# A change to a kernel

A Trainium2 kernel in raw Bass. Each change is traced through the code before it is run; then its result is given, and at the end why.

## The inputs

From the reference program:

~~~python
D_MODEL = 1024
BATCH = 1
SEQ = 256
DEPTH = 1
DEC_BATCH = 1
DEC_SEQ = 2048
PAST_LEN = 128
N_ATTN_HEADS = 4
QK_DIM = 64
V_DIM = 2 * QK_DIM
ATTN_WIDTH = N_ATTN_HEADS * V_DIM
QK_WIDTH = N_ATTN_HEADS * 2 * QK_DIM
N_FOURIER_GROUPS = 4
FOURIER_GROUP_DIM = 128
FOURIER_WIDTH = N_FOURIER_GROUPS * FOURIER_GROUP_DIM
MIX_WIDTH = ATTN_WIDTH + FOURIER_WIDTH
IN_WIDTH = 2 * QK_WIDTH + ATTN_WIDTH + FOURIER_WIDTH
D_FF = -(-8 * D_MODEL // (3 * 256)) * 256
ROPE_THETA = 10000.0
Q_BLOCK = 128
LN_EPS = 1e-5
ALPHA = (2 * DEPTH) ** 0.25
BETA = (8 * DEPTH) ** -0.25
N_MOD = 6
kernel_name = 'hymba_fnet_diffattn_deepnorm_encoder'
_drawn_inputs = setup_inputs
def setup_inputs(seed: int = 0) -> dict:
    key = jax.random.key(seed)
    ks = jax.random.split(key, 24)
    nrm = lambda k, shape, s: jax.random.normal(k, shape, jnp.float32) * s
    w_in = nrm(ks[4], (DEPTH, D_MODEL, IN_WIDTH), D_MODEL ** -0.5)
    v_scale = jnp.concatenate([jnp.ones((2 * QK_WIDTH,), jnp.float32),
                               jnp.full((ATTN_WIDTH,), BETA, jnp.float32),
                               jnp.ones((FOURIER_WIDTH,), jnp.float32)])
    w_in = w_in * v_scale
    return {
        'x_prompt': nrm(ks[0], (BATCH, SEQ, D_MODEL), 1.0),
        'x_sample': nrm(ks[1], (DEC_BATCH, DEC_SEQ, D_MODEL), 1.0),
        'c_prompt': nrm(ks[2], (BATCH, D_MODEL), 1.0),
        'c_sample': nrm(ks[3], (DEC_BATCH, D_MODEL), 1.0),
        'w_ada': nrm(ks[5], (DEPTH, D_MODEL, N_MOD * D_MODEL), 0.1 * D_MODEL ** -0.5),
        'b_ada': nrm(ks[6], (DEPTH, N_MOD * D_MODEL), 0.01),
        'w_in': w_in,
        'lambda_q1': nrm(ks[7], (DEPTH, QK_DIM), 0.1),
        'lambda_k1': nrm(ks[8], (DEPTH, QK_DIM), 0.1),
        'lambda_q2': nrm(ks[9], (DEPTH, QK_DIM), 0.1),
        'lambda_k2': nrm(ks[10], (DEPTH, QK_DIM), 0.1),
        'subln_g': 1.0 + nrm(ks[11], (DEPTH, V_DIM), 0.02),
        'w_fourier': nrm(ks[12], (DEPTH, N_FOURIER_GROUPS, FOURIER_GROUP_DIM, FOURIER_GROUP_DIM), FOURIER_GROUP_DIM ** -0.5),
        'w_out': nrm(ks[13], (DEPTH, MIX_WIDTH, D_MODEL), BETA * MIX_WIDTH ** -0.5),
        'ln1_g': 1.0 + nrm(ks[14], (DEPTH, D_MODEL), 0.02),
        'ln1_b': nrm(ks[15], (DEPTH, D_MODEL), 0.02),
        'w_gate': nrm(ks[16], (DEPTH, D_MODEL, D_FF), BETA * D_MODEL ** -0.5),
        'w_up': nrm(ks[17], (DEPTH, D_MODEL, D_FF), BETA * D_MODEL ** -0.5),
        'w_down': nrm(ks[18], (DEPTH, D_FF, D_MODEL), BETA * D_FF ** -0.5),
        'ln2_g': 1.0 + nrm(ks[19], (DEPTH, D_MODEL), 0.02),
        'ln2_b': nrm(ks[20], (DEPTH, D_MODEL), 0.02),
    }
def setup_inputs(seed=0):
    import zlib
    import numpy as np
    out = dict(_drawn_inputs(seed))
    spreads = {}
    factors = {'lambda_q1': 31.712,
     'lambda_k1': 49.64,
     'lambda_q2': 24.467,
     'lambda_k2': 38.392,
     'subln_g': 61.69,
     'ln1_g': 23.651,
     'ln1_b': 23.459,
     'ln2_g': 23.545,
     'ln2_b': 24.214,
     'w_gate': 4.852,
     'w_up': 4.733,
     'w_down': 4.731}
    for name, (base, spread) in spreads.items():
        noise = np.random.default_rng([zlib.crc32(name.encode()), seed]).standard_normal(out[name].shape)
        drawn = base * np.exp(spread * noise) if base else spread * noise
        out[name] = __import__('jax').numpy.asarray(drawn.astype(out[name].dtype))
    for name, factor in factors.items():
        out[name] = (out[name] * factor).astype(out[name].dtype)
    return out
~~~

## The kernel

This version passes the check below. Parts that the changes do not touch are left out, as marked.

~~~python
from contextlib import ExitStack
import math
import concourse.bass as bass
from concourse import mybir
F32 = mybir.dt.float32
F32R = mybir.dt.float32r
ALU = mybir.AluOpType
ACT = mybir.ActivationFunctionType
AX_X = mybir.AxisListType.X
P = 128
D = 1024
KD = D // P
PROMPT, SAMPLE = 256, 2048
PT, ST = PROMPT // P, SAMPLE // P
NT = PT + ST
HEADS, QK, MAPS = 4, 64, 2
# ... lines 17 to 20 left out
FT = FF // P
# ... lines 22 to 25 left out
BLOCK_TILES = 6
# ... lines 27 to 36 left out
    def sem(self, name):
        self.sems.append(self.nc.alloc_semaphore(f"{self.tag}_{name}"))
        return self.sems[-1]
# ... lines 40 to 65 left out
def w_in_piece(n):
    return n % KD, slice(n // KD * 512, (n // KD + 1) * 512)
LATER = (SH2 * D, SC2 * D, G1 * D, G2 * D)
def project(nc, keep, x, cT, w_ada, b_ada, lam_in, mod_rows, w_in, w_hi, rope, qs_d, ks_d, v_d, up_d, fold_d, b0_d, mid_d, q_landed, k_first, stored):
    with ExitStack() as ctx:
# ... lines 71 to 75 left out
        h_hi, h_lo = s.sb("h_hi", [P, 2, KD, P], F32R), s.sb("h_lo", [P, 2, KD, P], F32R)
# ... lines 77 to 103 left out
        cols = qk_tp[:, 0, 0, 0:4 * KD].rearrange("p (n r) -> p n r", r=2)
# ... lines 105 to 114 left out
        h_done, hhi_done, hlo_done = s.sem("h_done"), s.sem("hhi_done"), s.sem("hlo_done")
# ... lines 116 to 130 left out
        ORDER = list(range(PT, NT)) + list(range(PT))
# ... lines 132 to 141 left out
        def _(sp):
            def load_ada(u):
# ... lines 144 to 148 left out
                rows = slice(u % 2 * (D // 2), (u % 2 + 1) * (D // 2))
# ... lines 150 to 156 left out
            def load_attention():
                sp.wait_ge(qk_stored, 64 * ST)
                sp.wait_ge(chunk_done[0], NT)
                for i in range(4):
                    for part in range(2):
                        at = 4 * (i // 2) + i % 2 * 2
                        keys = slice(PROMPT + i % 2 * D, PROMPT + (i % 2 + 1) * D)
# ... lines 164 to 167 left out
            def store_qk(t):
                sp.wait_ge(qklo_done, t + 1)
                cols = slice(ORDER[t] * P, (ORDER[t] + 1) * P)
                for n, dram in ((0, qs_d), (1, ks_d)):
                    for part, tile in ((0, qk_hi), (1, qk_lo)):
                        sp.dma_start(dram[:, part].rearrange("h m c t -> (m c) h t")[:, :, cols],
# ... lines 174 to 187 left out
            def piece(n):
                if n >= NARROW + 8:
                    sp.wait_ge(w_lo_done, n - 7)
                elif n >= NARROW + 4:
                    sp.wait_ge(ada_w_used, KD)
                elif n >= 4:
                    sp.wait_ge(w_lo_done, n - 3)
                k, at = w_in_piece(n)
                place, landed, _ = raw_piece(n)
                sp.dma_start(place, w_in[k * P:(k + 1) * P, at]).then_inc(landed, 16)
# ... lines 198 to 253 left out
        def _(act):
            def split_h(t):
                act.wait_ge(h_done, t + 1)
                if t >= 2:
                    act.wait_ge(chunk_done[3], t - 1)
                nc.scalar.activation(h_hi[:, t % 2, :, :], h_raw[:], ACT.Copy).then_inc(hhi_done, 1)
# ... lines 260 to 264 left out
            def split_w(n):
                k, at = w_in_piece(n)
                place, landed, use = raw_piece(n)
                act.wait_ge(landed, 16 * use)
                nc.scalar.activation(w_hi[:, k, at], place, ACT.Copy).then_inc(w_hi_done, 1)
# ... lines 270 to 274 left out
            nc.scalar.activation(h_hi[:, 0, 0:KD // 2, :], h_raw[:, 0:KD // 2, :], ACT.Copy).then_inc(hhi_half, 1)
            act.wait_ge(h_done, 1)
            nc.scalar.activation(h_hi[:, 0, KD // 2:, :], h_raw[:, KD // 2:, :], ACT.Copy).then_inc(hhi_done, 1)
            for n in range(10, SPLIT_AHEAD):
                split_w(n)
            for t in range(NT):
                if t + 1 < NT:
                    split_h(t + 1)
# ... lines 283 to 297 left out
        def _(pool):
# ... lines 299 to 301 left out
            def split_l(t):
                pool.wait_ge(hhi_done, t + 1)
                if t >= 2:
                    pool.wait_ge(chunk_done[3], t - 1)
                nc.gpsimd.tensor_tensor(h_lo[:, t % 2, :, :], h_raw[:], h_hi[:, t % 2, :, :].bitcast(F32),
                                        ALU.subtract).then_inc(hlo_done, 1)
            def differences(k):
# ... lines 309 to 313 left out
                nc.gpsimd.tensor_tensor(pair[:, 1::2, :], u[:, 0::2, :], u[:, 1::2, :], ALU.subtract).then_inc(minus_done, 1)
            def fold_odd(k):
                pool.wait_ge(minus_done, k + 1)
                pool.wait_ge(plus_done, k + 1)
                nc.gpsimd.tensor_tensor(u[:, 2, :], pair[:, 1, :], pair[:, 3, :], ALU.subtract)
# ... lines 319 to 332 left out
            nc.gpsimd.tensor_tensor(h_lo[:, 0, 0:KD // 2, :], h_raw[:, 0:KD // 2, :], h_hi[:, 0, 0:KD // 2, :].bitcast(F32),
                                    ALU.subtract).then_inc(hlo_half, 1)
            pool.wait_ge(hhi_done, 1)
            nc.gpsimd.tensor_tensor(h_lo[:, 0, KD // 2:, :], h_raw[:, KD // 2:, :], h_hi[:, 0, KD // 2:, :].bitcast(F32),
                                    ALU.subtract).then_inc(hlo_done, 1)
# ... lines 338 to 352 left out
        def _(pe):
# ... lines 354 to 362 left out
            def products(c, k, slot):
                cols = slice(c * 512, (c + 1) * 512)
                nc.tensor.matmul(acc[:, c, :], h_hi[:, slot, k, :], w_hi[:, k, cols], start=(k == 0), stop=False)
                nc.tensor.matmul(acc[:, c, :], h_hi[:, slot, k, :], w_lo[:, k, cols], start=False, stop=False)
                return nc.tensor.matmul(acc[:, c, :], h_lo[:, slot, k, :], w_hi[:, k, cols], start=False,
# ... lines 368 to 402 left out
            for n in range(2 * KD):
                m = nc.tensor.transpose(cols[:, n, :], rows[:, n * P:(n + 1) * P], keep["ident"][0:2, 0:2])
            m.then_inc(cols_done, 1)
            pe.wait_ge(hlo_half, 1)
            for t in range(NT):
# ... lines 408 to 411 left out
                for c in range(4):
                    if t and c < 2:
                        pe.wait_ge(turned_done, 2 * t + c - 1)
                    elif t:
# ... lines 416 to 436 left out
        def _(dve):
            half = QK // 2
            def norm(t):
# ... lines 440 to 448 left out
                nc.vector.tensor_scalar(x_in[:, slot, :], x_in[:, slot, :], mv[:, slot, 0:1], mv[:, slot, 3:4],
                                        ALU.subtract, ALU.mult).then_inc(xn_done, 1)
# ... lines 451 to 461 left out
            def rotate(t, c):
# ... lines 463 to 466 left out
                src = acc[:, c, :].rearrange("p (m d) -> p m d", d=QK)
# ... lines 468 to 471 left out
                nc.vector.tensor_tensor(direct, src, table(0, 0, QK), ALU.mult)
                nc.vector.tensor_tensor(cross[:, :, 0:half], src[:, :, half:QK], table(1, 0, half), ALU.mult)
                nc.vector.tensor_tensor(cross[:, :, half:QK], src[:, :, 0:half], table(1, half, QK),
                                        ALU.mult).then_inc(turned_done, 1)
            def split_qk(t):
                dve.wait_ge(qkhi_done, t + 1)
                nc.vector.tensor_tensor(qk_lo[:], qk_tp[:], qk_hi[:].bitcast(F32), ALU.subtract).then_inc(qklo_done, 1)
            def fold_even(k):
# ... lines 480 to 486 left out
                nc.vector.tensor_tensor(u[:, 1, :], pair[:, 0, :], pair[:, 2, :], ALU.subtract).then_inc(even_done, 1)
# ... lines 488 to 502 left out
            def take_sums(n):
                dve.wait_ge(sums_done, n + 1)
                at = slice(4 * (n % 2), 4 * (n % 2) + 4)
# ... lines 506 to 510 left out
            def split_w(n):
                k, at = w_in_piece(n)
                dve.wait_ge(w_hi_done, n + 1)
                nc.vector.tensor_tensor(w_lo[:, k, at], raw_piece(n)[0], w_hi[:, k, at].bitcast(F32),
                                        ALU.subtract).then_inc(w_lo_done, 1)
# ... lines 516 to 523 left out
            def take_cols():
                dve.wait_ge(cols_done, 1)
                for n in range(2):
                    nc.vector.tensor_scalar(keep["mod"][:, n * KD:(n + 1) * KD, :], cols[:, n * KD:(n + 1) * KD, :],
# ... lines 528 to 537 left out
            nc.vector.tensor_tensor(lam_s[:, 4:5], lam_s[:, 3:4], lam_s[:, 2:3], ALU.subtract)
# ... lines 539 to 613 left out
def ring_order():
    place = {}
    for N in range(LAST_STEP):
        C = N - 2
        for g in range(4):
            for m in quads_with(turned_in, N) if g == 1 else ():
                place["y", m] = len(place)
            for m in quads_with(lambda m: turned_in(m) + 2, N) if g == 3 else ():
                place["z", m] = len(place)
            if 0 <= C < STEPS and g < w_items(C):
                place[C, g] = len(place)
    return place
# ... lines 626 to 629 left out
def load_queries(sp, w_hi, qs_d, m, landed):
    head, pair = divmod(m, ST // 2)
    cols = slice(PROMPT + pair * 2 * P, PROMPT + (pair + 1) * 2 * P)
    for form in range(2):
        for part in range(2):
            rows = slice((part ^ form) * QK, (part ^ form) * QK + QK)
            i = 4 * (m % 2) + 2 * form
            sp.dma_start(w_hi[rows, i:i + MAPS, 512:768].bitcast(F32),
                         qs_d[head, part].rearrange("m c t -> c m t")[:, :, cols]).then_inc(landed[m % 2], 16)
def attention(nc, keep, w_hi, q_landed, k_first, left, qs_d, ks_d, v_d, att_d, ahead, up_d, tab_p, w_f, chan):
    with ExitStack() as ctx:
        s = Scope(nc, ctx, "att")
        SC = QK ** -0.5
        HALF = ST // 2 * P
        place = ring_order()
# ... lines 645 to 702 left out
        def _(sp):
# ... lines 704 to 718 left out
            def load_prompt():
                sp.wait_ge(s_done, half_place(ST * 3, 0, 0))
                for part in range(2):
                    for form in range(2):
                        rows = slice((part ^ form) * QK, (part ^ form) * QK + QK)
# ... lines 724 to 731 left out
            for part in range(2):
                rows = slice(part * QK, (part + 1) * QK)
                for mp in range(MAPS):
                    sp.dma_start(k_p[rows, mp].bitcast(F32), ks_d[:, part, mp].rearrange("h c t -> c h t")[:, :, 0:PROMPT]).then_inc(p_landed, 16)
            for N in range(LAST_STEP + 1):
# ... lines 737 to 753 left out
                for m in quads_with(lambda m: turned_in(m) + 3, N):
                    sp.wait_ge(*split_of(m))
                    for part, tile in ((0, f_hi), (1, f_lo)):
                        src = tile[:, m % 2, :].bitcast(F32)
                        if is_prompt(last_of(m)):
                            i = 2 * (last_of(m) - SAMPLE_STEPS)
                            sp.dma_start(att_d[part, i:i + 2].rearrange("h c t -> c h t")[:, :, 0:PROMPT],
                                         src.rearrange("p (h t) -> p h t", h=2)).then_inc(stored[m % 2], 16)
                        else:
                            head, quarter = divmod(m, ST // 4)
                            cols = slice(PROMPT + quarter * 512, PROMPT + (quarter + 1) * 512)
                            sp.dma_start(att_d[part, head][:, cols], src).then_inc(stored[m % 2], 16)
# ... lines 766 to 769 left out
        def _(pe):
            def scores(N, mp, h):
# ... lines 772 to 774 left out
                if is_prompt(N):
                    if N == SAMPLE_STEPS and mp == 0:
                        pe.wait_ge(p_landed, 16 * 12)
                    for i in range(2):
                        head = 2 * (N - SAMPLE_STEPS) + i
                        for t in range(PT):
                            tokens = slice(t * P, (t + 1) * P)
# ... lines 782 to 784 left out
                else:
# ... lines 786 to 792 left out
                    tokens = slice(N % 2 * P, (N % 2 + 1) * P)
# ... lines 794 to 799 left out
            def turn(key, tiles):
                if place[key]:
                    pe.wait_ge(ring_read, place[key])
# ... lines 803 to 811 left out
            def sum_values(m, chunk):
                if chunk == 0:
                    N = last_of(m)
                    pe.wait_ge(ring_read, place[N, w_items(N) - 1] + 1)
# ... lines 816 to 819 left out
                    elif m % (ST // 4) == 0:
                        head = m // (ST // 4)
                        pe.wait_ge(v_landed[head % 2], 16 * (head // 2 + 1))
                if is_prompt(last_of(m)):
                    i, t = divmod(chunk, PT)
# ... lines 825 to 851 left out
        def _(act):
            def take(key):
                act.wait_ge(ring_full, place[key] + 1)
            def store_weights(C, item):
# ... lines 856 to 859 left out
                if is_prompt(C):
                    dst = w_p[:, m % 2, 2 * item:2 * item + 2, :].rearrange("p k (t q) -> p t k q", t=PT)
                    src = ring[:].rearrange("p (t k) q -> p t k q", t=PT)
                else:
                    dst = w[:, m % 2, 4 * item:4 * item + 4, C % 4 * P:(C % 4 + 1) * P]
                    src = ring[:]
                nc.scalar.activation(dst, src, ACT.Copy).then_inc(ring_read, 1)
            def exponential(N, mp, h):
# ... lines 868 to 873 left out
                if is_prompt(N):
                    act.wait_ge(bound_done, quad_of(N) - 1)
                    for i in range(4):
                        cols = slice(i * PROMPT, (i + 1) * PROMPT)
                        m = nc.scalar.activation(e[:, cols], sc[:, x % 3, cols], ACT.Exp, bias=bias[:, i:i + 1], scale=SC,
# ... lines 879 to 883 left out
            for N in range(LAST_STEP):
                C = N - 2
                for g in range(4):
                    for m in quads_with(turned_in, N) if g == 0 else ():
                        act.wait_ge(sum_done, m + 1)
                        if m >= 2:
                            act.wait_ge(ring_full, place["y", m - 2] + 1)
# ... lines 891 to 907 left out
        def _(pool):
# ... lines 909 to 920 left out
            def squares(m):
                pool.wait_ge(ring_read, place["y", m] + 1)
# ... lines 923 to 925 left out
            def rescale(m):
# ... lines 927 to 932 left out
                if m >= 2:
                    pool.wait_ge(ring_full, place["z", m - 2] + 1)
                nc.gpsimd.tensor_tensor(z[:, slot], y[:, slot], rstd[:, slot].unsqueeze(2).to_broadcast([P, 4, P]),
                                        ALU.mult).then_inc(zs_done, 1)
            def split_out(m):
                pool.wait_ge(ring_read, place["z", m] + 1)
# ... lines 939 to 942 left out
                nc.gpsimd.tensor_tensor(f_lo[:, m % 2, :], f_raw[:, m % 2, :], f_hi[:, m % 2, :].bitcast(F32),
                                        ALU.subtract).then_inc(flo_done, 1)
# ... lines 945 to 956 left out
        def _(dve):
# ... lines 958 to 994 left out
            def weigh(B, half):
                if is_prompt(B):
                    parts = [(slice(i * PROMPT, (i + 1) * PROMPT), i) for i in (2 * half, 2 * half + 1)]
                else:
                    parts = [(slice(half * HALF, (half + 1) * HALF), 0)]
                for cols, i in parts:
                    m = nc.vector.scalar_tensor_tensor(e0[:, B % 3, cols], e1[:, B % 2, cols], ratio[:, B % 2, i:i + 1],
                                                       e0[:, B % 3, cols], ALU.mult, ALU.add)
                m.then_inc((w_done, w2_done)[half], 1)
            def variance(m):
                slot = m % 2
                if is_late(m):
                    dve.wait_ge(ring_read, place["y", m] + 1)
# ... lines 1008 to 1020 left out
            def split_out(m):
                dve.wait_ge(ring_read, place["z", m] + 1)
# ... lines 1023 to 1025 left out
                nc.vector.tensor_tensor(f_lo[:, m % 2, :], f_raw[:, m % 2, :], f_hi[:, m % 2, :].bitcast(F32),
                                        ALU.subtract).then_inc(flo_late, 1)
# ... lines 1028 to 1052 left out
OPERANDS = 7
H_B11, H_T2, H_T3, H_B21, H_T4, H_T1, H_B22 = range(OPERANDS)
CHUNKS = PT + 4 * 4
PROMPT_SET = -1
def chunk_place(i):
    return (PROMPT_SET, i) if i < PT else divmod(i - PT, 4)
# ... lines 1059 to 1062 left out
def fourier_to_end(nc, keep, ahead, x, fold_d, b0_d, mid_d, up_d, tab_p, tab_s, signs, att_d, w_out, mod_rows, ln1_g, ln1_b, x1_d, h7_d,
                   total_d, w_gu, w_dn, ln2_g, ln2_b, y):
    with ExitStack() as ctx:
# ... lines 1066 to 1112 left out
        signs_done = s.sem("signs_done")
        chan_done, chi_done, clo_done = s.sem("chan_done"), s.sem("chi_done"), s.sem("clo_done")
        b0hi_done, b0lo_done = s.sem("b0hi_done"), s.sem("b0lo_done")
        chunk_used, shi_done, slo_done = s.sem("chunk_used"), s.sem("shi_done"), s.sem("slo_done")
        mid_summed, midhi_done, midlo_done = s.sem("mid_summed"), s.sem("midhi_done"), s.sem("midlo_done")
        mid_mixed, mid_out = s.sem("mid_mixed"), s.sem("mid_out")
        mixed, fp_done, direct_done, combined = s.sem("mixed"), s.sem("fp_done"), s.sem("direct_done"), s.sem("combined")
        row1_landed = s.sem("row1_landed")
        m_landed = [s.sem("m_landed0"), s.sem("m_landed1")]
# ... lines 1122 to 1127 stand in the diff
        x1_stored = [s.sem("x1_stored0"), s.sem("x1_stored1")]
        h2_stored = [s.sem("h2_stored0"), s.sem("h2_stored1")]
        tsum_done, tsum_stored = s.sem("tsum_done"), s.sem("tsum_stored")
        BLOCKS, TILES, PARTS = NT // BLOCK_TILES, BLOCK_TILES, FT // 2
        PAIRS = TILES // 2
        HALF = PAIRS * P
        BANKS = 2 * TILES
        CHUNKS7 = OPERANDS * PAIRS
        RINGS = (6, 8, 8)
        DOWN_ORDER = (0, 2, 1, 3, 4, 5)
        A_ORDER = ((0, 0), (1, 0), (1, 1), (0, 1))
        w_hi, w_lo = cut(0, 512, "j", j=OPERANDS), cut(3584, 512, "j", j=OPERANDS)
        dn_hi, dn_lo = cut(7168, D, "i", i=2), cut(9216, D, "i", i=2)
        h_hi, h_lo = ([cut(first if j == 0 else rest + (j - 1) * 4 * HALF, HALF, "k", k=4) for j in range(OPERANDS)]
# ... lines 1142 to 1161 left out
        hhi_done, hlo_pool, hlo_dve = s.sem("hhi_done"), s.sem("hlo_pool"), s.sem("hlo_dve")
# ... lines 1163 to 1175 left out
        def parts(step, first=0):
            for G in range(first, BLOCKS * PARTS):
                step(G // PARTS, G % PARTS, G)
        def dn(m):
            return bank[:, (6, 7, 0, 1)[m % 4], :]
        def place_of(F):
            return "io" if F % (2 * PARTS) == 2 else "raw"
# ... lines 1183 to 1186 left out
        def raw_ready(F):
            sem = {"io": io_landed, "raw": raw_landed}[place_of(F)]
            return sem, 32 * sum(place_of(f) == place_of(F) for f in range(F + 1))
# ... lines 1190 to 1194 left out
        def closes(part):
            return part == PARTS - 1
        def is_last(b, part):
            return b == BLOCKS - 1 and closes(part)
        def norms_late(b, part):
            return b > 0 and 2 <= part < 2 + TILES
        def late_place(b, part):
            return TILES * (b - 1) + part - 2
        LAST = NT - TILES
        def last_gate(n, half):
            return gate2[:, half * 512:(half + 1) * 512] if n < TILES - PT else (both, less)[half]
        def gated_dn(n):
# ... lines 1207 to 1212 stand in the diff
                return spare[:, i - 4, :]
            return (io if i < 4 else dn_raw)[:, i % 4 // 2, i % 2 * 512:(i % 2 + 1) * 512]
        def h_ready(b, c):
            i = c % RINGS[b]
            before = sum(len(range(i, CHUNKS7, RINGS[e])) for e in range(b) if i < RINGS[e])
            return h_landed[i], 16 * (before + c // RINGS[b] + 1)
        def f_of(t):
            if t < PT:
                return f_p[:, :, t * P:(t + 1) * P]
            k, quarter = divmod(t - PT, 4)
            return f_all[:, k, :, quarter, :]
        @block.sync
        def _(sp):
# ... lines 1226 to 1237 left out
            def load_m(r):
                if r >= 2:
                    sp.wait_ge(acc_done, r - 1)
# ... lines 1241 to 1250 left out
            def store_operand(t, j, src, done):
                pos = (t - PT) % NT
                dst = h7_d[pos // BLOCK_TILES, j, pos % BLOCK_TILES // 2].rearrange("p (k q) -> p k q", q=P)
                sp.dma_start(dst, src).then_inc(done, 16)
# ... lines 1255 to 1264 left out
            def store_sums(t):
                sp.wait_ge(tsum_done, t // 2 + 1)
                for j, src in ((H_T2, t2), (H_T3, t3), (H_T1, t1), (H_T4, t4)):
                    store_operand(t, j, src, tsum_stored)
            def operands_stored(t):
                sp.wait_ge(h2_stored[0], 32 * (t // 2))
                sp.wait_ge(h2_stored[1], 16 * (t // 2))
                sp.wait_ge(tsum_stored, 64 * (t // 2))
            def weights(F):
                G, which = divmod(F, 2)
                before = [f for f in range(F) if place_of(f) == "raw"]
                if F == 0:
                    sp.wait_ge(mlo_done, PT + 8)
# ... lines 1278 to 1293 stand in the diff
                    sp.dma_start(dn_raw[:, i, :], w_dn.rearrange("t p (i c) -> t i p c", i=2)[part][i]).then_inc(dnraw_landed[i], 16)
# ... lines 1295 to 1305 stand in the diff
                elif c == 4 and b == 0:
                    sp.wait_ge(mlo_done, NT)
                elif c == 0 and b > 1:
                    sp.wait_ge(late_stored, 16 * TILES * (b - 1))
                elif c == 4 and b:
                    sp.wait_ge(dnlo_done, 2 * PARTS * b)
                sp.dma_start(h_in(b, c), h7_d[b, j, q]).then_inc(h_ready(b, c)[0], 16)
            def store_total(b, pos):
                j = DOWN_ORDER[pos]
                sp.wait_ge(added, BANKS * (PARTS * (b + 1) - 1) + 2 * pos + 2)
# ... lines 1316 to 1330 left out
            def finish(n):
                j = DOWN_ORDER[n]
                for half in range(2):
                    cols = slice(half * 512, (half + 1) * 512)
                    sp.wait_ge(y_done, LAST + 2 * n + half + 1)
                    sp.dma_start(y[FFN_ORDER[LAST + j]][:, cols], total[:, j, cols]).then_inc(y_stored, 16)
# ... lines 1337 to 1358 left out
            for r in range(NT - 1):
# ... lines 1360 to 1368 left out
                if r == 15:
                    operands_stored(PT + TILES)
                    for c in range(4):
                        hidden(0, c // PAIRS, c % PAIRS)
# ... lines 1373 to 1379 left out
            for c in range(6, CHUNKS7):
                hidden(0, c // PAIRS, c % PAIRS)
# ... lines 1382 to 1400 left out
            def step(b, part, G):
# ... lines 1402 to 1419 left out
                if closes(part) and not is_last(b, part):
                    for c in range(CHUNKS7):
                        hidden(b + 1, c // PAIRS, c % PAIRS)
# ... lines 1423 to 1432 left out
            sp.wait_ge(wlo_done, OPERANDS * 2 * PARTS * BLOCKS)
# ... lines 1434 to 1442 left out
        def _(act):
# ... lines 1444 to 1469 left out
            def split_m(t):
                if t < PT:
                    act.wait_ge(chunk_used, PT + 1)
                else:
                    act.wait_ge(combined, 2)
                    act.wait_ge(acc_done, t - 1)
# ... lines 1476 to 1505 left out
            def split_w(F, j):
# ... lines 1507 to 1509 left out
                    act.wait_ge(wsum_done, 2 * F + 1)
                if j == 6:
                    act.wait_ge(wsum_done, 2 * F + 2)
                if F:
                    act.wait_ge(prod_done, OPERANDS * (F - 1) + j + 1)
                else:
                    act.wait_ge(mixed, GROUPS * 5)
                nc.scalar.activation(w_hi[:, j, :], operand(F, j), ACT.Copy).then_inc(whi_done, 1)
# ... lines 1518 to 1525 stand in the diff
                    nc.scalar.activation(h_hi[j][:, :, q * P:(q + 1) * P], src, ACT.Copy).then_inc(hhi_done, 1)
            def split_down(G, i):
                act.wait_ge(dnraw_landed[i], 16 * (G + 1))
                if G:
                    act.wait_ge(dn_done, BANKS * G)
                nc.scalar.activation(dn_hi[:, i, :], dn_raw[:, i, :], ACT.Copy).then_inc(dnhi_done, 1)
            def copy_first(F, dst):
                act.wait_ge(prod_done, OPERANDS * F + 1)
# ... lines 1534 to 1578 left out
            split_m(1)
            split_sums(3)
            for t in range(1, NT - 1):
                if t + 1 < NT:
                    split_m(t + 1)
                for j in {14: (0, 1, 2, 3), 15: (4, 5, 6)}.get(t, ()):
                    split_w(0, j)
                if t == NT - 2:
                    split_h(0, 0)
# ... lines 1588 to 1595 stand in the diff
            split_h(0, 3)
            split_h(0, 4)
            modulate(NT - 3)
            moments1(NT - 2)
            split_h(0, 5)
            normalise1(NT - 2)
            split_h(0, 6)
            def step(b, part, G):
                F = 2 * G
# ... lines 1605 to 1610 left out
                if part == 0:
                    for j in range(OPERANDS):
# ... lines 1613 to 1636 left out
                for j in range(OPERANDS):
                    if j == 2 and refills:
                        split_h(b + 1, 0)
# ... lines 1640 to 1650 left out
                if refills:
                    for j in range(1, OPERANDS):
                        if j == 5:
                            first_of_gate(G + 1)
                        split_h(b + 1, j)
# ... lines 1656 to 1672 left out
        def _(pool):
            def split_table(i):
                pool.wait_ge(tabhi_done, i + 1)
                nc.gpsimd.tensor_tensor(tab_lo[:, i % 2, :], tab_raw[i % 3], tab_hi[:, i % 2, :].bitcast(F32),
                                        ALU.subtract).then_inc(tablo_done, 1)
            def split_wo(k):
                pool.wait_ge(wo_hi_done, k + 1)
                nc.gpsimd.tensor_tensor(wo_lo[:, k, :], wo_raw[:, k % 2, :], wo_hi[:, k, :].bitcast(F32),
                                        ALU.subtract).then_inc(wo_lo_done, 1)
            def split_m(t):
                pool.wait_ge(mhi_done, t + 1)
                nc.gpsimd.tensor_tensor(m_lo[:, t % 2, HEADS:, :], f_of(t), m_hi[:, t % 2, HEADS:, :].bitcast(F32),
                                        ALU.subtract).then_inc(mlo_done, 1)
# ... lines 1686 to 1697 left out
            def scale_and_shift(t):
                slot = t % 2
                if t == 0:
                    pool.wait_ge(row1_landed, 64)
                pool.wait_ge(normed1, t + 1)
                if t >= 2:
                    pool.wait_ge(x1_stored[slot], 16 * (t // 2))
                    pool.wait_ge(n2_done, t - 1)
                nc.gpsimd.tensor_tensor(x1[:, slot, :], res[slot], norm1_g, ALU.mult)
                pool.drain()
                nc.gpsimd.tensor_tensor(x1[:, slot, :], x1[:, slot, :], norm1_b, ALU.add).then_inc(x1_done, 1)
            def split_w(F, j):
# ... lines 1710 to 1716 stand in the diff
                    cols = slice(q * P, (q + 1) * P)
                    nc.gpsimd.tensor_tensor(h_lo[j][:, :, cols], src, h_hi[j][:, :, cols].bitcast(F32), ALU.subtract).then_inc(hlo_pool, 1)
            def split_a(G, n):
                i, c = A_ORDER[n]
                pool.wait_ge(ahi_done, 4 * G + n + 1)
                nc.gpsimd.tensor_tensor(a_lo[:, i, c, :], sil[:, i, c, :], a_hi[:, i, c, :].bitcast(F32), ALU.subtract).then_inc(alo_done, 1)
            def rstd(N, at):
                pool.wait_ge(var_done, N + 1)
                nc.gpsimd.tensor_tensor(at[:, 3:4], at[:, 2:3], keep["minus_half"][:], ALU.pow)
                pool.drain()
                nc.gpsimd.tensor_tensor(at[:, 5:6], at[:, 4:5], at[:, 3:4], ALU.mult).then_inc(rstd_done, 1)
            def gate_sums(G, n):
# ... lines 1729 to 1731 left out
                for half in range(2) if n >= TILES - PT else (None,):
                    cols = slice(0, D) if half is None else slice(half * 512, (half + 1) * 512)
                    tile = total[:, DOWN_ORDER[n], cols]
# ... lines 1735 to 1748 left out
            for t in range(NT - 1):
# ... lines 1750 to 1753 left out
                if t == NT - 2:
                    split_h(0, 0)
# ... lines 1756 to 1758 left out
                if t < NT - 2:
                    scale_and_shift(t)
            split_h(0, 1)
            split_h(0, 2)
            rstd1(NT - 1)
            split_h(0, 3)
            split_h(0, 4)
            rstd2(NT - 2)
            split_h(0, 5)
            split_h(0, 6)
            def step(b, part, G):
                F = 2 * G
                refills = closes(part) and not is_last(b, part)
                if norms_late(b, part - 1):
# ... lines 1773 to 1780 stand in the diff
                if refills:
                    for j in range(3):
                        split_w(F + 2, j)
                    split_a(G, 0)
                    split_a(G, 1)
                    split_w(F + 2, 3)
                    split_h(b + 1, 0)
                    split_a(G, 2)
# ... lines 1789 to 1791 left out
                    for j in range(1, OPERANDS):
                        split_h(b + 1, j)
                elif is_last(b, part):
# ... lines 1795 to 1798 left out
                else:
                    for j in range(OPERANDS):
# ... lines 1801 to 1820 left out
        def _(pe):
            def sums(i):
# ... lines 1823 to 1835 left out
                for g in range(GROUPS):
                    if part == 0 and k == 0 and g >= 2:
                        pe.wait_ge((midlo_done, mid_out)[g - 2], 1)
                    rows = slice(g * P, (g + 1) * P)
# ... lines 1840 to 1851 left out
            def channels(dst, tr, g, hi, lo, start, stop):
                rows = slice(g * P, (g + 1) * P)
# ... lines 1854 to 1856 left out
            def mix_channels(part):
                for g in range(GROUPS):
                    pe.wait_ge(slo_done, GROUPS * (part + 1) + g + 1)
                    if part == PROMPT_SET:
                        for tr in range(2):
                            cols = slice(tr * PROMPT, (tr + 1) * PROMPT)
                            m = channels(bank[:, first_bank(part) + g, 0:PROMPT], tr, g, sum_hi[:, g, cols], sum_lo[:, g, cols],
# ... lines 1864 to 1878 left out
            def products(t, half):
# ... lines 1880 to 1885 left out
                        pe.wait_ge(gated1, t - 1)
                else:
                    pe.wait_ge(mlo_done, t + 1)
                for k in range(4 * half, 4 * half + 4):
                    if t == 0:
                        pe.wait_ge(wo_lo_done, k + 1)
                    for c in range(2):
                        cols = slice(c * 512, (c + 1) * 512)
                        dst = acc[:, slot, c, :]
# ... lines 1895 to 1900 stand in the diff
                pe.wait_ge(n2_done, t + 1)
                if t:
                    pe.wait_ge(h2_done, t)
                else:
                    pe.wait_ge(combined, 2)
                for k in range(KD):
                    m = nc.tensor.transpose(tp[:, k, :], x1_n[:, k * P:(k + 1) * P], keep["ident"][:])
                m.then_inc(tp_done, 1)
            for tr in range(2):
# ... lines 1910 to 1929 left out
                if t < NT - 1:
                    turn(t - 2)
            def phase(b, part, F):
                for j in range(OPERANDS):
                    if F == 0 and j == 2:
                        pe.wait_ge(gated1, NT - 1)
                    if F == 0 and j == 3:
                        turn(NT - 3)
                    if F == 2 and j == 6:
# ... lines 1939 to 1946 stand in the diff
                    elif j > 4:
                        pe.wait_ge(bank_read[bank], 2 * F + 1)
                    elif F:
                        pe.wait_ge(bank_read[bank], F if bank in (0, 3) else 2 * F)
                    dst = gu[:, bank, 0:HALF]
                    for k in range(4):
                        cols = slice(k * P, (k + 1) * P)
                        nc.tensor.matmul(dst, w_hi[:, j, cols], h_hi[j][:, k, :], start=(k == 0), stop=False)
                        nc.tensor.matmul(dst, w_hi[:, j, cols], h_lo[j][:, k, :], start=False, stop=False)
                        m = nc.tensor.matmul(dst, w_lo[:, j, cols], h_hi[j][:, k, :], start=False, stop=(k == 3))
                    m.then_inc(prod_done, 1)
            def down(G):
                pe.wait_ge(dnlo_done, 2 * G + 2)
                for m_ in range(BANKS):
                    pos, half = divmod(m_, 2)
                    q, c = divmod(DOWN_ORDER[pos], 2)
# ... lines 1963 to 1973 left out
                    tokens = slice(q * P, (q + 1) * P)
                    for i in range(2):
                        cols = slice(half * 512, (half + 1) * 512)
                        nc.tensor.matmul(dst, a_hi[:, i, c, tokens], dn_hi[:, i, cols], start=(i == 0), stop=False)
                        nc.tensor.matmul(dst, a_hi[:, i, c, tokens], dn_lo[:, i, cols], start=False, stop=False)
                        m = nc.tensor.matmul(dst, a_lo[:, i, c, tokens], dn_hi[:, i, cols], start=False, stop=(i == 1))
# ... lines 1980 to 1991 left out
        def _(dve):
            def split_op(i):
                dve.wait_ge(ophi_done, i + 1)
                nc.vector.tensor_tensor(op_lo[:, i % 3, :], op_raw[i % 3], op_hi[:, i % 3, :].bitcast(F32),
                                        ALU.subtract).then_inc(oplo_done, 1)
            def split_sums(part):
                for g in range(GROUPS):
                    dve.wait_ge(shi_done, GROUPS * (part + 1) + g + 1)
                    nc.vector.tensor_tensor(sum_lo[:, g, :], bank[:, first_bank(part) + g, :], sum_hi[:, g, :].bitcast(F32),
                                            ALU.subtract).then_inc(slo_done, 1)
            def combine(par):
                base = first_bank(2 * par + 1)
                dve.wait_ge(direct_done, GROUPS * (par + 1))
                for g in range(GROUPS):
# ... lines 2006 to 2010 left out
                    nc.vector.tensor_tensor(f0[:, :, par::2], near(cos), near(sin), ALU.subtract)
                    if par:
                        nc.vector.tensor_tensor(f3[:, :, 1::2], near(cos), near(sin), ALU.add)
                        far_cos, far_sin = (tile[:, 256:].rearrange("p (k c) -> p k c", k=4) for tile in (cos, sin))
                        nc.vector.tensor_tensor(f2[:, ::-1, ::-2], far_cos, far_sin, ALU.subtract)
                        m = nc.vector.tensor_tensor(f1[:, ::-1, ::-2], far_cos, far_sin, ALU.add)
                    else:
# ... lines 2018 to 2020 left out
                        nc.vector.tensor_tensor(f2[:, 3:0:-1, 126::-2], far_cos, far_sin, ALU.subtract)
                        nc.vector.tensor_tensor(f1[:, 3:0:-1, 126::-2], far_cos, far_sin, ALU.add)
                        nc.vector.tensor_tensor(f2[:, 0, 126:0:-2], cos[:, 449:], sin[:, 449:], ALU.subtract)
                        m = nc.vector.tensor_tensor(f1[:, 0, 126:0:-2], cos[:, 449:], sin[:, 449:], ALU.add)
                if par == 0:
                    quarter = bank[:, base:base + GROUPS, 256]
                    nc.vector.tensor_tensor(f_all[:, 0, :, 2, 0], direct[:, :, 256], quarter, ALU.subtract)
                    m = nc.vector.tensor_tensor(f_all[:, 0, :, 3, 0], direct[:, :, 256], quarter, ALU.add)
                m.then_inc(combined, 1)
            def variance1(slot, src):
                for i in range(2):
                    nc.vector.bn_stats(stats1[:, i, :], src[:, i * 512:(i + 1) * 512])
# ... lines 2033 to 2036 left out
            def operands(t):
# ... lines 2038 to 2043 left out
                nc.vector.tensor_tensor(t1, b12, b11, ALU.subtract)
                nc.vector.tensor_tensor(t3, b22, b12, ALU.subtract)
                dve.drain()
                nc.vector.tensor_tensor(t2, b22, t1, ALU.subtract)
                dve.drain()
                nc.vector.tensor_tensor(t4, b21, t2, ALU.subtract).then_inc(tsum_done, 1)
            def residual1(t):
# ... lines 2051 to 2053 left out
                dve.wait_ge(acc_done, t + 1)
# ... lines 2055 to 2063 left out
            def normalise1(t):
                dve.wait_ge(rstd1_done, t + 1)
                nc.vector.tensor_scalar(res[t % 2], res[t % 2], mv1[:, 0, t % 2, 0:1], mv1[:, 0, t % 2, 3:4],
                                        ALU.subtract, ALU.mult).then_inc(normed1, 1)
            def scale_and_shift(t):
                slot = t % 2
                dve.wait_ge(x1_stored[slot], 16 * (t // 2))
                dve.wait_ge(n2_done, t - 1)
                nc.vector.tensor_tensor(x1[:, slot, :], res[slot], norm1_g, ALU.mult)
                dve.drain()
                nc.vector.tensor_tensor(x1[:, slot, :], x1[:, slot, :], norm1_b, ALU.add).then_inc(x1_done, 1)
            def sums_w(F):
                dve.wait_ge(*raw_ready(F))
                if F:
                    dve.wait_ge(wlo_done, OPERANDS * F)
                both, less = sums_of(F)
                nc.vector.tensor_tensor(both, raw_block(F, 1, 0), raw_block(F, 1, 1), ALU.add)
                dve.drain()
                nc.vector.tensor_tensor(raw_block(F, 1, 0), raw_block(F, 0, 0), raw_block(F, 1, 0), ALU.subtract)
                nc.vector.tensor_tensor(less, both, raw_block(F, 0, 0), ALU.subtract).then_inc(wsum_done, 1)
            def last_sum_w(F):
                less = sums_of(F)[1]
# ... lines 2086 to 2096 stand in the diff
            def take(F, j, first, dst):
                dve.wait_ge(prod_done, OPERANDS * F + j + 1)
                return nc.vector.tensor_tensor(dst, first, gu[:, j % 4, 0:HALF], ALU.add)
            def take_u(F, c):
                dve.wait_ge(x_done, F + 1)
                take(F, 1, c[:, 0, 0, :], c[:, 0, 1, :]).then_inc(bank_read[1], 1)
                dve.drain()
            def take_v(F, c):
                take(F, 2, c[:, 0, 1, :], c[:, 1, 1, :]).then_inc(bank_read[2], 1)
# ... lines 2106 to 2140 left out
            def gate_last(n):
                G = PARTS * BLOCKS - 1
                if n == 0:
                    dve.wait_ge(wlo_done, OPERANDS * 2 * PARTS * BLOCKS)
# ... lines 2145 to 2189 left out
            for i in range(CHUNKS):
                split_op(i)
                if i == 0:
                    for tr in range(2):
                        dve.wait_ge(chi_done, tr + 1)
                        nc.vector.tensor_tensor(chan_lo[:, tr, :], bank[:, 4 + tr, :], chan_hi[:, tr, :].bitcast(F32),
                                                ALU.subtract).then_inc(clo_done, 1)
                if i == 1:
                    dve.wait_ge(b0hi_done, 1)
                    nc.vector.tensor_tensor(b0_lo, b0_raw, b0_hi.bitcast(F32), ALU.subtract).then_inc(b0lo_done, 1)
                    dve.wait_ge(midhi_done, 1)
                    nc.vector.tensor_tensor(mid_lo[:], bank[:, 6, 0:2 * GROUPS].rearrange("p (g c) -> p g c", c=2),
                                            mid_hi[:].bitcast(F32), ALU.subtract).then_inc(midlo_done, 1)
# ... lines 2203 to 2223 left out
            split_h(0, 0)
            normalise1(NT - 2)
            operands(NT - 6)
            split_h(0, 1)
            split_h(0, 2)
            residual1(NT - 1)
            scale_and_shift(NT - 2)
            def step(b, part, G):
# ... lines 2232 to 2246 left out
                def beside_up(m):
                    if refills and m in (1, 3, 5, 7):
                        split_h(b + 1, m // 2 + 1)
# ... lines 2250 to 2252 left out
                if opens:
                    split_h(b, 5 if b else 3)
                take_v(F, sil)
                if opens and b:
                    split_h(b, 6)
                    sums_w(F + 1)
                if G == 0:
                    normalise1(NT - 1)
                    split_h(0, 4)
# ... lines 2262 to 2265 left out
                take_c11(F, sil)
                if G == 0:
                    split_h(0, 5)
                    split_h(0, 6)
                take_c21(F, sil)
                take_c22(F, sil)
                if not (opens and b):
                    sums_w(F + 1)
# ... lines 2274 to 2279 stand in the diff
                if is_last(b, part):
                    residual(2)
                elif G:
                    sums_w(F + 2)
                if G:
                    split_down(G, 0)
                take_v(F + 1, up)
                if closes(part):
# ... lines 2288 to 2304 left out
                if refills:
                    split_h(b + 1, 0)
# ... lines 2307 to 2320 left out
def layer(nc, a):
# ... lines 2322 to 2333 left out
    h7_d = scratch("scr_h7_d", [NT // BLOCK_TILES, OPERANDS, BLOCK_TILES // 2, P, 512])
# ... lines 2335 to 2418 left out
~~~

## The check

Each version is built for the chip and then run in the instruction-level simulator with its race detector on. The run must end, and the outputs must be finite and agree with the reference within bounds. A version can fail by a data race, a semaphore race, a deadlock, NaN or inf, wrong values, a read of memory that it has not written, or a refusal by the build. The simulator fills memory that was never written with NaN and refuses most reads of bytes that still belong to an earlier tile. The race detector takes semaphore waits and drains, with what follows from them, as order. Queue order serves between TensorE's matmuls and transposes, except in the row-tile case below; on another engine it does not order a compute instruction's write after an earlier compute instruction's read, whatever the distance. It also counts as data races, when nothing orders them, two engines on one PSUM bank and 32-partition quadrant, reads included; two matmuls from different row tiles of one tiling mode into one bank and quadrant; and two Pool instructions in which different Q7 cores both read or both write the same 16 partitions, the cores being counted from each operand's start partition. A wait on an engine's compute instruction covers its earlier compute instructions. Most reads of SBUF or PSUM bytes last written under another tensor's name are refused, padding included.

## Change 1, to the kernel above

~~~diff
--- before.py
+++ after.py
@@ -1122,6 +1122,7 @@
         x_landed = s.sem("x_landed")
         mhi_done, mlo_done = s.sem("mhi_done"), s.sem("mlo_done")
         acc_done, gated1, summed1 = s.sem("acc_done"), s.sem("gated1"), s.sem("summed1")
+        wo_used = s.sem("wo_used")
         var1_done, rstd1_done, normed1, x1_done = s.sem("var1_done"), s.sem("rstd1_done"), s.sem("normed1"), s.sem("x1_done")
         var2_done, rstd2_done, n2_done = s.sem("var2_done"), s.sem("rstd2_done"), s.sem("n2_done")
         tp_done, h2_done = s.sem("tp_done"), s.sem("h2_done")
@@ -1207,6 +1208,15 @@
             return raw[:, n % 4, :, :].rearrange("p h c -> p (h c)") if n % 4 < 2 else dn_raw[:, n % 4 - 2, :]
         def chunk_of(b, j, q):
             return CHUNKS7 * b + PAIRS * j + q
+        def on_vector(b, j):
+            return (1, 2) if b == 0 and j in (2, 4, 6) else (2,)
+        def low_half(b, j, q):
+            vector = q in on_vector(b, j)
+            n = sum((p in on_vector(e, i)) == vector for e in range(b + 1) for i in range(OPERANDS) for p in range(PAIRS)
+                    if (e, i, p) <= (b, j, q))
+            return (hlo_dve if vector else hlo_pool), n
+        def low_halves(b):
+            return [low_half(b, OPERANDS - 1, q) for q in (on_vector(b, OPERANDS - 1)[0] - 1, PAIRS - 1)]
         def h_in(b, c):
             i = c % RINGS[b]
             if b == 0 and i >= 4:
@@ -1278,16 +1288,16 @@
                 if place_of(F) == "raw" and before:
                     sp.wait_ge(wlo_done, OPERANDS * (before[-1] + 1))
                 if place_of(F) == "io":
-                    sp.wait_ge(hlo_pool, 2 * OPERANDS * (G // PARTS + 1))
-                    sp.wait_ge(hlo_dve, OPERANDS * (G // PARTS + 1))
+                    for done in low_halves(G // PARTS):
+                        sp.wait_ge(*done)
                 for i in range(2):
                     sp.dma_start(raw_rows(F, i), w_gu[G % PARTS, which].rearrange("p (i c) -> i p c", i=2)[i]).then_inc(raw_ready(F)[0], 16)
             def down_weights(part, G):
                 if G == 0:
                     sp.wait_ge(x1_done, NT)
                 elif part == 0:
-                    sp.wait_ge(hlo_pool, 2 * OPERANDS * (G // PARTS + 1))
-                    sp.wait_ge(hlo_dve, OPERANDS * (G // PARTS + 1))
+                    for done in low_halves(G // PARTS):
+                        sp.wait_ge(*done)
                 else:
                     sp.wait_ge(dnlo_done, 2 * G)
                 for i in range(2):
@@ -1295,11 +1305,7 @@
             def hidden(b, j, q):
                 c = PAIRS * j + q
                 if c >= RINGS[b]:
-                    before, place = divmod(c - RINGS[b], PAIRS)
-                    if place == 2:
-                        sp.wait_ge(hlo_dve, OPERANDS * b + before + 1)
-                    else:
-                        sp.wait_ge(hlo_pool, 2 * (OPERANDS * b + before) + place + 1)
+                    sp.wait_ge(*low_half(b, *divmod(c - RINGS[b], PAIRS)))
                 elif c == 0 and b == 0:
                     sp.wait_ge(mlo_done, PT + 12)
                     sp.wait_ge(wlo_done, OPERANDS)
@@ -1518,8 +1524,10 @@
             def split_h(b, j):
                 if b:
                     act.wait_ge(prod_done, OPERANDS * (2 * PARTS * b - 1) + j + 1)
+                elif j > 4:
+                    act.wait_ge(acc_done, NT)
                 elif j:
-                    act.wait_ge(acc_done, NT)
+                    act.wait_ge(wo_used, (3, 4, 6, 7)[j - 1])
                 for q in range(PAIRS):
                     act.wait_ge(*h_ready(b, PAIRS * j + q))
                     src = h_in(b, PAIRS * j + q).rearrange("p (k t) -> p k t", t=P)
@@ -1588,8 +1596,9 @@
                 elif t >= 2:
                     modulate(t - 2)
                 moments1(t - 1)
+                if t == NT - 2:
+                    split_h(0, 1)
                 normalise1(t - 1)
-            split_h(0, 1)
             split_h(0, 2)
             modulate(NT - 4)
             first_of_gate(0)
@@ -1710,7 +1719,9 @@
                 pool.wait_ge(whi_done, OPERANDS * F + j + 1)
                 nc.gpsimd.tensor_tensor(w_lo[:, j, :], operand(F, j), w_hi[:, j, :].bitcast(F32), ALU.subtract).then_inc(wlo_done, 1)
             def split_h(b, j):
-                for q in range(2):
+                for q in range(PAIRS):
+                    if q in on_vector(b, j):
+                        continue
                     r = chunk_of(b, j, q)
                     pool.wait_ge(hhi_done, r + 1)
                     src = h_in(b, PAIRS * j + q).rearrange("p (k t) -> p k t", t=P)
@@ -1773,8 +1784,6 @@
                     shift(io[:, 1, :]).then_inc(y_done, 1)
                 for j in range(OPERANDS):
                     split_w(F + 1, j)
-                if G == 0:
-                    scale_and_shift(NT - 1)
                 if norms_late(b, part):
                     rstd(late_place(b, part), mv[:, 0, :])
                     scale(late_place(b, part), io[:, 1, :])
@@ -1895,6 +1904,8 @@
                         nc.tensor.matmul(dst, m_hi[:, slot, k, :], wo_hi[:, k, cols], start=(k == 0), stop=False)
                         nc.tensor.matmul(dst, m_hi[:, slot, k, :], wo_lo[:, k, cols], start=False, stop=False)
                         m = nc.tensor.matmul(dst, m_lo[:, slot, k, :], wo_hi[:, k, cols], start=False, stop=(k == KD - 1))
+                    if t == NT - 1 and k < KD - 1:
+                        m.then_inc(wo_used, 1)
                 if half:
                     m.then_inc(acc_done, 1)
             def turn(t):
@@ -1939,8 +1950,10 @@
                         turn(NT - 1)
                     pe.wait_ge(wlo_done, OPERANDS * F + j + 1)
                     if part == 0:
-                        pe.wait_ge(hlo_pool, 2 * OPERANDS * b + 2 * j + 2)
-                        pe.wait_ge(hlo_dve, OPERANDS * b + j + 1)
+                        pe.wait_ge(*low_half(b, j, 0))
+                        if len(on_vector(b, j)) == 1:
+                            pe.wait_ge(*low_half(b, j, 1))
+                        pe.wait_ge(*low_half(b, j, 2))
                     bank = j % 4
                     if j == 4:
                         pe.wait_ge(x_done, F + 1)
@@ -2086,11 +2099,12 @@
                 dve.wait_ge(wlo_done, OPERANDS * F + 2)
                 nc.vector.tensor_tensor(less, raw_block(F, 0, 1), less, ALU.subtract).then_inc(wsum_done, 1)
             def split_h(b, j):
-                r = chunk_of(b, j, 2)
-                dve.wait_ge(hhi_done, r + 1)
-                src = h_in(b, PAIRS * j + 2).rearrange("p (k t) -> p k t", t=P)
-                cols = slice(2 * P, 3 * P)
-                nc.vector.tensor_tensor(h_lo[j][:, :, cols], src, h_hi[j][:, :, cols].bitcast(F32), ALU.subtract).then_inc(hlo_dve, 1)
+                for q in on_vector(b, j):
+                    r = chunk_of(b, j, q)
+                    dve.wait_ge(hhi_done, r + 1)
+                    src = h_in(b, PAIRS * j + q).rearrange("p (k t) -> p k t", t=P)
+                    cols = slice(q * P, (q + 1) * P)
+                    nc.vector.tensor_tensor(h_lo[j][:, :, cols], src, h_hi[j][:, :, cols].bitcast(F32), ALU.subtract).then_inc(hlo_dve, 1)
             def split_down(G, i):
                 dve.wait_ge(dnhi_done, 2 * G + i + 1)
                 nc.vector.tensor_tensor(dn_lo[:, i, :], dn_raw[:, i, :], dn_hi[:, i, :].bitcast(F32), ALU.subtract).then_inc(dnlo_done, 1)
@@ -2274,6 +2288,8 @@
                 take_c12(F, sil)
                 if opens:
                     last_sum_w(F + 1)
+                if G == 0:
+                    scale_and_shift(NT - 1)
                 if part:
                     down(b, part - 1, G - 1, beside_gate)
                 take_u(F + 1, up)
~~~

### Trace

1. Inventory, in diff order.
 - New semaphore `wo_used`.
 - New helpers `on_vector`, `low_half`, `low_halves` over `hlo_dve` and `hlo_pool`.
 - SP `weights` and `down_weights` wait through `low_halves`; `hidden` waits through `low_half`.
 - ACT `split_h(0, 1..4)` waits on `wo_used` 3, 4, 6, 7 instead of `acc_done` 18.
 - ACT `split_h(0, 1)` moves ahead of `normalise1(15)`.
 - Pool `split_h` skips the chunks given to DVE.
 - Pool loses `scale_and_shift(17)`.
 - PE `products(17, ...)` increments `wo_used`; PE `phase` gets new low-half waits.
 - DVE `split_h` loops over `on_vector`; DVE gains `scale_and_shift(17)` after `last_sum_w(1)`.

2. Are the counts of `low_half` those that the engines produce? For block 0, DVE takes q = 2 for every j and also q = 1 for j = 2, 4, 6, so 7 + 3 = 10. Pool takes 2,2,1,2,1,2,1 = 11. First trip: `low_half(0,0,0)` is (pool,1), `(0,0,1)` is (pool,2), `(0,0,2)` is (dve,1). Middle: `(0,2,0)` is pool 5, `(0,2,1)` is dve 3, `(0,2,2)` is dve 4. Last of block 0: `(0,6,0)` is pool 11, `(0,6,2)` is dve 10. In block 1 the last are pool 11 + 14 = 25 and dve 10 + 7 = 17. Both engines go up in j and then in q, so tuple order equals production order.

3. `low_halves(b)`: for b = 0, `(1, 2)[0] - 1` = 0, giving pool 11; for b = 1, `(2,)[0] - 1` = 1, giving pool 25. The other member is q = 2 on DVE. Both are the engines' last increments for the block. PE waits q = 0, then q = 1 only when Pool has it, then q = 2; where DVE has q = 1, the q = 2 count is one higher and covers it.

4. Ring reuse in block 0, with RINGS 6: chunk c waits for the low half of chunk c-6. Chunk 13 waits for chunk 7 = (2,1), dve 3; chunk 19 waits for chunk 13 = (4,1), a DVE split in the step. Does that add a cycle? Chunk 20 waited for DVE's split of chunk 14 before, in the same DVE call `split_h(0, 4)`. Chunk 19 now waits on the same call, one instruction earlier. That call follows `take_u(0)`, which needs `x_done`. ACT has `first_of_gate(0)` ahead of `split_h(0, 3)`, which fits that need, though its body is left out. The dependence of ACT's `split_h(0, 6)` on that DVE call is not new. Chunks 7 and 8 need chunks 1 and 2, both split earlier. No new cycle.

5. `wo_used`: `products(17, 0)` runs k 0..3 and `products(17, 1)` runs k 4..7. The increment sits on the last matmul of each k, after both c, for k < 7: values 1..7. At k = 7 the same `m` takes only `acc_done`, so no instruction has two increments. Matmuls complete in program order, so a count of n covers all reads of `wo_hi` and `wo_lo` rows 0..n-1.

6. Are 3, 4, 6, 7 large enough? Each h operand is 4*384 = 1536 words and each k row of the weights is 1024 words. The place of `wo_hi`, `wo_lo` and the `rest` values is left out. If `h_hi` 1..6 (9216 words) starts where `wo_hi` does and `h_lo` 1..6 follows it directly, `h_lo[1]` starts 1024 words into `wo_lo`. Then j = 1 covers 1024..2560 and needs k 0..2, so 3. j = 2 ends at 4096, so 4. j = 3 ends at 5632, so 6. j = 4 ends at 7168, so 7. j = 5 ends at 8704 and needs all 8, hence `acc_done`. `h_hi` needs 2, 3, 5, 6, which is less; its j = 6 enters `wo_lo`, again under `acc_done`. The constants match this packing exactly, but it is inferred.

7. The low halves are written by Pool and DVE after `wait_ge(hhi_done, r + 1)`. ACT increments that only after its `wo_used` wait, so the `h_lo` writes follow PE's reads by a chain. Hidden loads use `h_in`, not the weight area.

8. ACT's `split_h(0, 1)` now precedes `normalise1(15)`. Can it hang? It needs `wo_used` 3, in half 0 of tile 17. `split_m(17)` is issued at the head of the t = 16 trip. PE first runs `turn(14)`: `n2_done` 15 and `h2_done` 14, presumably from ACT's trip t = 15 (the ACT bodies are left out). Tile 17's PSUM slot needs `gated1` 16, tile 15's residual on DVE. None needs tile 15's second norm. Chunks 4 and 5 need `mlo_done` 18, from Pool. SP's exact lines between are left out. `moments1(15)` still comes first.

9. `scale_and_shift(17)` on DVE: the Pool copy waited for `normed1` 18, and the DVE body has no such wait. Is `res[1]` read stale? `normalise1(17)` runs on DVE at G = 0 after `take_v`. Queue order is not completion: the Trainium skill, VectorE page, warns that a same-engine read after write is not safe. Between them `sums_w(1)` runs, since `not (opens and b)` holds for b = 0, and it contains `dve.drain()`. That orders the read.

10. Its other waits: `x1_stored[1]` 16*8 = 128 covers tiles 1..15, and `n2_done` 16 covers the reader of tile 15 in `x1` slot 1. `dve.drain()` parts multiply from add. The operands were already legal for the DVE call of tile 16. The `row1_landed` wait belongs to Pool's tile 0; Pool's `x1_done` followed it, and `n2_done` is evidently downstream of `x1_done`.

11. Does the move delay anything into a cycle? The old Pool call followed all seven `split_w(1, j)`. ACT's `split_w(1, 6)` waits `wsum_done` 4, which `last_sum_w(1)` gives. The new call comes straight after `last_sum_w(1)`, so it depends on nothing later than before; its two extra waits concern tile 15, finished by then. `down_weights(0)` still waits `x1_done` 18, and both last increments come from DVE in order.

12. Removed Pool waits: `normed1`, `x1_stored`, `n2_done` and one drain. The next printed Pool work waits on its own semaphores. Could `take_u(1, up)` now overwrite what the new call reads? Before, Pool read `res[1]` with nothing ordering it against that DVE write, so an overlap would have raced in the passing version.

13. Weighing. The riskiest new access is the write of `h_hi[1]` and `h_lo[1]` over weight rows while tile 17 still multiplies; `act.wait_ge(wo_used, (3, 4, 6, 7)[j - 1])` closes it if the packing is as in step 6. A left-out line still using the old `hlo_pool` multiples, or a semaphore count near the limit, remains unseen. No printed line leads to a failure, so a pass is forecast.

Verdict before the run: it passes the check (chance of passing: 85 in 100).

### Result

The version passed the check. It also gave the right result on a Trainium2 chip.

## Why change 1 passed

A near version failed with a data race:

~~~text
RaceCondition: Single-core race (core 0)
WRITE(tail_plain) without proper synchronization with prior op READ(tail_plain) which is Pool instruction #629, but this WRITE is only synchronized with Pool instructions through #628. The current op is SDMA packets on HWDGE queue of SP (qSPDynamicHW) engines 0,1,2,3,4,5,6,7,8,9,10,11,12,13,14,15 (#738 on engine 0).
Prior Instruction I-15641 :  PL TensorTensor wait:S[tail_hhi_done]>=41 out=[dt.float32r@tail_rounded_set+28288:[[35840, 128], [384, 4], [1, 128]]] in=[dt.float32@tail_plain_set+5632:[[17408, 128], [1, 512]], dt.float32@tail_rounded_set+19072:[[35840, 128], [384, 4], [1, 128]]] op=AluOpType.subtract  update:S[tail_hlo_pool]++1
[cut]
~~~

From that version to this one:

~~~diff
--- before.py
+++ after.py
@@ -1217,5 +1217,5 @@
             return (hlo_dve if vector else hlo_pool), n
         def low_halves(b):
-            return [low_half(b, OPERANDS - 1, q) for q in (0, PAIRS - 1)]
+            return [low_half(b, OPERANDS - 1, q) for q in (on_vector(b, OPERANDS - 1)[0] - 1, PAIRS - 1)]
         def h_in(b, c):
             i = c % RINGS[b]
~~~

The fragile place is `low_halves`, which must name the last Pool increment of a block before SP refills `io` or `dn_raw`. In block 0, DVE takes q = 1 of j = 6, so Pool ends at q = 0 with count 11. In block 1, `on_vector` is `(2,)`, so Pool ends at q = 1 with count 25. The line `for q in (on_vector(b, OPERANDS - 1)[0] - 1, PAIRS - 1)` selects q = 0 and q = 1 respectively.

The near version used `(0, PAIRS - 1)`, giving 24 in block 1. The Pool read in its message waits for `tail_hhi_done` 41, so r = 40 = 21 + 3 * 6 + 1, which is block 1, j = 6, q = 1: the 25th Pool increment. Coverage stops at Pool #628, and #629 is that read. The DVE wait, 17, does not reach that Pool read. The writing DMA is likely one from `weights`.

The deciding rule is that a wait on an engine's compute instruction covers it and its earlier compute instructions, as the check's text says, and none after it, as the message shows. The code's counts show where that falls.

The trace in hindsight. The forecast was right. Steps 2 and 3 decided it: their counts 11 and 10, then 25 and 17, recount correctly, and step 3 tests the very q choice that the near version got wrong. Step 6 rested on a packing that is not printed. The near message supports half of it: offsets 28288 and 19072 differ by 9216, so the low operands follow the high ones directly. Where `wo_hi` starts stays unprinted, but the pass settles for the simulator that 3, 4, 6, 7 suffice. Step 8 rested on left-out ACT and SP lines, and the pass settles its hang doubt. Step 12's remark about the old Pool read is an inference; not run.

To carry over. When chunks move between two engines in only some blocks, recount for each block which chunk is each engine's last, and check that every buffer-reuse wait for a whole block, such as those through `low_halves`, reaches that count.
